# A change to a kernel

A Trainium2 kernel in raw Bass. Each change is traced through the code before it is run; then its result is given, and at the end why.

## The inputs

From the reference program:

~~~python
D_MODEL = 2048
BATCH = 1
SEQ = 256
DEPTH = 2
N_A_LAYERS = max(DEPTH // 2, 1)
N_B_LAYERS = DEPTH - N_A_LAYERS
SSM_EXPAND = 2
D_INNER = SSM_EXPAND * D_MODEL
SSM_HEAD_DIM = 64
SSM_HEADS = D_INNER // SSM_HEAD_DIM
SSM_GROUPS = 8
D_STATE = 128
D_CONV = 4
CHUNK = 128
GN = SSM_GROUPS * D_STATE
CONV_DIM = D_INNER + 2 * GN
D_IN_PROJ = D_INNER + CONV_DIM + SSM_HEADS
ATT_HEAD_DIM = 64
ATT_HEADS = D_MODEL // ATT_HEAD_DIM
KV_HEADS = 4
Q_PER_KV = ATT_HEADS // KV_HEADS
Q_WIDTH = ATT_HEADS * ATT_HEAD_DIM
KV_WIDTH = KV_HEADS * ATT_HEAD_DIM
WINDOW = 128
ROT_DIM = ATT_HEAD_DIM // 4
ROPE_THETA = 500000.0
ALPHA = (2.0 * DEPTH) ** 0.25
BETA = (8.0 * DEPTH) ** -0.25
EPS = 1e-5
DEPTH_2 = 1
N_MIXERS = 2
GRID_W = 64
NA_HEADS = 16
NA_HEAD_DIM = D_MODEL // NA_HEADS
WIN_H = 8
WIN_W = 16
ML_PROJ_FACTOR = 2
ML_INNER = ML_PROJ_FACTOR * D_MODEL
ML_HEADS = 4
ML_HEAD_DIM = ML_INNER // ML_HEADS
ML_QKV_BLOCK = 4
ML_CONV_K = 4
ML_CHUNK = 64
MLP_HIDDEN = 4 * D_MODEL
def setup_inputs(seed=0):
    out = dict(first_inputs(seed))
    for name, value in second_inputs(seed + 1).items():
        if name != "x":
            out[name + "_2"] = value
    return out
def setup_inputs(seed=0):
    import zlib
    import numpy as np
    out = dict(_drawn_inputs(seed))
    spreads = {}
    factors = {'a_conv_b': 5.252,
     'a_norm_w': 7.383,
     'kv_b': 8.0,
     'b_q_bias': 8.0,
     'b_sinks': 8.0,
     'norm_mix_2': 7.775,
     'norm_mlp_2': 9.415,
     'na_q_gain_2': 8.0,
     'na_k_gain_2': 8.0,
     'na_rel_bias_2': 2.903}
    for name, (base, spread) in spreads.items():
        noise = np.random.default_rng([zlib.crc32(name.encode()), seed]).standard_normal(out[name].shape)
        drawn = base * np.exp(spread * noise) if base else spread * noise
        out[name] = __import__('jax').numpy.asarray(drawn.astype(out[name].dtype))
    for name, factor in factors.items():
        out[name] = (out[name] * factor).astype(out[name].dtype)
    return out
~~~

## The kernel

This version passes the check below. Parts that the changes do not touch are left out, as marked.

~~~python
from contextlib import ExitStack
import numpy as np
import concourse.bass as bass
from concourse import mybir
P = 128
D = 2048
T = 256
NT = T // P
KT = D // P
ND = D // 512
D_INNER = 4096
NH_S = 64
NG = 8
HG = NH_S // NG
CONV_DIM = 6144
DT_COL = D_INNER + CONV_DIM
# ... lines 17 to 38 left out
I32 = mybir.dt.int32
# ... lines 40 to 47 left out
C_DSK = C_SINK + 32
NCOL = C_DSK + NH_S
K_ID, K_TRI, K_ATT, K_FREQ = 0, 128, 512, 896
NCON = 904
def plan():
    u = []
    def b(tag, w, col):
        return [("B", tag + (i,), w, 4 * i, col) for i in range(4)]
    def out_proj(g):
# ... lines 57 to 64 stand in the diff
        if g:
            u += b(("z", g), "a_w_in", g * 512)
            u += out_proj(g - 1)
    u += out_proj(NG - 1)
    u += b(("kv", 0), "kv_w", 0)
    gates = [("A", ("g", j, i), "b_w_in", D + j * 512 + i * P) for j in range(KVH) for i in range(4)]
    for j, n in enumerate((2, 2, 4, 8)):
        u += b(("q", j), "b_w_in", j * 512) + gates[:n]
        gates = gates[n:]
    for nb in range(ND):
# ... lines 75 to 78 left out
    for nb in range(ND):
        u += b(("no", nb), "na_w_o_2", nb * 512)
    for s in range(QT):
# ... lines 82 to 84 left out
        u += [("A", ("up", s, i), "mlp_w1_2", (16 * s + i) * P) for i in range(first, 16)]
        u += [("B", ("down", s, nb, i), "mlp_w2_2", 16 * s + 4 * i, nb * 512) for nb in range(ND) for i in range(4)]
    return u
def pieces12(x, n):
    out = []
    for _ in range(n):
        step = 2.0 ** (np.floor(np.log2(abs(x))) - 11)
        p = float(np.round(x / step) * step)
        out.append(p)
        x -= p
    return out
class Lines:
# ... lines 97 to 100 left out
    def sem(self, name):
        s = self.ctx.enter_context(self.nc.semaphore(name))
        self.n[name] = 0
        return (name, s)
    def put(self, eng, fn, after, sem=None, by=1):
        waits = {}
        for w in after:
            for name, s, v in (w if isinstance(w, list) else [w]):
                if v > waits.get(name, (s, 0))[1]:
                    waits[name] = (s, v)
        self.q[eng].append((fn, waits, sem, by))
        if sem is None:
            return []
        self.n[sem[0]] += by
        return [(sem[0], sem[1], self.n[sem[0]])]
    def run(self, eng, e):
        seen = {}
        for fn, waits, sem, by in self.q[eng]:
            for name, (s, v) in waits.items():
                if seen.get(name, 0) < v:
# ... lines 121 to 123 left out
            if sem is not None:
                r.then_inc(sem[1], by)
def stack_kernel(nc, wst, xT, xtok, pos, cols, rows, nabias, consts, out, dbg=None, upto=None):
# ... lines 127 to 129 left out
    NU = len(units)
    scratch = nc.dram_tensor("cum_scratch", [NH_S, T], F32, kind="Internal").ap()
    with ExitStack() as ctx:
        L = Lines(nc, ctx)
        def sb(name, shape, dt=F32):
            return ctx.enter_context(nc.sbuf_tensor(name, shape, dt))
        s_raw = [L.sem(f"s_raw{i}") for i in range(3)]
        s_hi, s_lo, s_mm = L.sem("s_hi"), L.sem("s_lo"), L.sem("s_mm")
        s_act, s_dve, s_pe, s_pool = L.sem("s_act"), L.sem("s_dve"), L.sem("s_pe"), L.sem("s_pool")
        s_out = L.sem("s_out")
        raw = sb("raw", [P, 3, 2048])
        whi = sb("whi", [P, 3, 2048], F32R)
        wlo = sb("wlo", [P, 3, 2048], F32R)
        A1h = sb("A1h", [P, KT, T], F32R)
        A1l = sb("A1l", [P, KT, T], F32R)
        A2h = sb("A2h", [P, KT, T], F32R)
        A2l = sb("A2l", [P, KT, T], F32R)
        XR = sb("XR", [P, NT, D])
        CO = sb("CO", [P, NCOL])
        KO = sb("KO", [P, NCON])
        SM = sb("SM", [P, 512])
        W = sb("W", [P, 11904])
        bank = [ctx.enter_context(nc.psum_tensor(f"bank{i}", [P, 512], F32)) for i in range(8)]
        def A(fn, *after):
            return L.put("act", fn, after, s_act)
        def V(fn, *after):
            return L.put("dve", fn, after, s_dve)
        def G(fn, *after):
            return L.put("pool", fn, after, s_pool)
        def M(fn, *after, sig=False):
            return L.put("pe", fn, after, s_pe if sig else None)
        def load_dma(dst, src, sem, *after):
            return L.put("sync", lambda e: e.dma_start(dst, src), after, sem, 16)
        def dma(dst, src, name, *after):
            return load_dma(dst, src, L.sem(name), *after)
        def act(out_, in_, func, *after, **kw):
            return A(lambda e: e.activation(out_, in_, func, **kw), *after)
        def tt(out_, a, b, op, *after):
            return V(lambda e: e.tensor_tensor(out_, a, b, op), *after)
        def ts(out_, a, s1, s2, op0, op1, *after):
            if s2 is None:
                return V(lambda e: e.tensor_scalar(out_, a, s1, None, op0), *after)
            return V(lambda e: e.tensor_scalar(out_, a, s1, s2, op0, op1), *after)
        def stt(out_, a, s, b, op0, op1, *after):
            return V(lambda e: e.scalar_tensor_tensor(out=out_, in0=a, scalar=s, in1=b, op0=op0, op1=op1), *after)
        def ttr(out_, a, b, scale, init, op0, op1, acc, *after):
            return V(lambda e: e.tensor_tensor_reduce(out=out_, in0=a, in1=b, scale=scale, scalar=init,
                                                      op0=op0, op1=op1, accum_out=acc), *after)
        def vcopy(out_, in_, *after):
            return V(lambda e: e.tensor_copy(out_, in_), *after)
        def transpose(out_, in_, *after, sig=False, n=P):
            return M(lambda e: e.transpose(out_, in_, KO[0:n, K_ID:K_ID + n]), *after, sig=sig)
# ... lines 182 to 186 left out
        S_COS = 8
        S_SIN = 40
        S_BN = 72
        S_MV = 120
        S_RS = 124
        S_NB = 126
        S_R2 = 128
        S_SS = 130
# ... lines 195 to 201 stand in the diff
        side_free = [[] for _ in range(5)]
        nxt_bank = [0]
        nxt_side = [0]
        def side_bank():
            nxt_side[0] += 1
            return nxt_side[0] % 5
        def main_bank():
# ... lines 209 to 215 stand in the diff
                                      *([hi_tok[u - 3], lo_tok[u - 3]] if u >= 3 else []))
        def hi(u):
            if u < NU and u not in hi_tok:
                s = u % 3
                hi_tok[u] = L.put("act", lambda e: e.activation(whi[:, s, :], raw[:, s, :], ACT.Copy),
                                  [raw_tok[u], mm_tok[u - 3]], s_hi)
        def lo(u):
            if u < NU and u not in lo_tok:
                s = u % 3
# ... lines 225 to 263 stand in the diff
            low = A1l[:, 4 * c:4 * c + 4, :].rearrange("p k t -> p (k t)")
            th = act(h, xs, ACT.Copy, xc_tok[c])
            tl = tt(low, xs, h, ALU.subtract, xc_tok[c], th)
# ... lines 267 to 282 stand in the diff
            s = u % 3
# ... lines 284 to 290 stand in the diff
                    mm(o, wl, ah[:, k, :], False, False)
                else:
                    mm_tok[u] = signalled(lambda e: e.matmul(o, wl, ah[:, k, :], start=False, stop=True))
            return [mm_tok[u]]
        def b_half(u, t, b, ah, al, kt0, toks, first, last, ks=range(4)):
            s = u % 3
            o = bank[b][:, :]
# ... lines 298 to 304 stand in the diff
                mm(o, low, wh, False, False)
                if k < 3:
                    mm(o, h, wl, False, False)
                else:
                    done = signalled(lambda e, o=o, h=h, wl=wl: e.matmul(o, h, wl, start=False, stop=last))
                    if t == 1:
                        mm_tok[u] = done
                    return done
        def add_to_residual(nb, t, b, done, scale=1.0):
            x = XR[:, t, nb * 512:(nb + 1) * 512]
            if scale == 1.0:
                k = tt(x, bank[b][:, :], x, ALU.add, done, xr_tok[t][nb])
            else:
                k = stt(x, x, scale, bank[b][:, :], ALU.mult, ALU.add, done, xr_tok[t][nb])
            main_free[b] = k
            xr_tok[t][nb] = k
        bn_tok = [[None] * ND for _ in range(NT)]
        def bn_piece(nb, t):
            bn_tok[t][nb] = V(lambda e: e.bn_stats(out=SM[:, S_BN + t * 24 + nb * 6:S_BN + t * 24 + nb * 6 + 6],
                                                   in_=XR[:, t, nb * 512:(nb + 1) * 512]), xr_tok[t][nb])
        ss_tok = [[None] * ND for _ in range(NT)]
        def square_piece(nb, t, junk, *after):
            ss_tok[t][nb] = act(junk, XR[:, t, nb * 512:(nb + 1) * 512], ACT.Square, xr_tok[t][nb], *after,
                                accum_out=SM[:, S_A + 4 * t + nb:S_A + 4 * t + nb + 1])
        def rms_rstd(t, dst, eps):
            k = V(lambda e: e.tensor_reduce(SM[:, S_SS + t:S_SS + t + 1], SM[:, S_A + 4 * t:S_A + 4 * t + 4],
# ... lines 331 to 333 left out
        tr_tok = [None] * ND
        class Turner:
# ... lines 336 to 340 left out
            def norm(self, n):
                if n < 2 * ND:
                    self.n_tok[n] = self.norm_piece(n // 2, n % 2)
            def turn(self, n):
# ... lines 345 to 347 left out
                for pr in range(2):
                    b = (2 * n + pr) % 5
                    for i in range(2):
                        f = (2 * pr + i) * P
                        pt = transpose(side[b][:, i * P:(i + 1) * P], self.src(t, c)[:, f:f + P], self.n_tok[n],
                                       side_free[b], t_ko, sig=True)
# ... lines 354 to 367 left out
            def halve(self, n):
                c, t = n // 2, n % 2
                tmp = self.tmp[t].rearrange("p (k c) -> p k c", k=4)
                h, low = A1h[:, 4 * c:4 * c + 4, t * P:(t + 1) * P], A1l[:, 4 * c:4 * c + 4, t * P:(t + 1) * P]
                th = act(h, tmp, ACT.Copy, self.e)
                tl = tt(low, tmp, h, ALU.subtract, th, self.e)
                self.free[t] = tl
                for k in range(4 * c, 4 * c + 4):
                    a1_tok[k][t] = th + tl
# ... lines 377 to 379 left out
            def quarter(self, c):
                if c >= ND:
                    return
                for pr in range(2):
# ... lines 384 to 397 left out
                    th = act(A1h[:, k:k + 2, :], tmp, ACT.Copy, e)
                    tl = tt(A1l[:, k:k + 2, :], tmp, A1h[:, k:k + 2, :], ALU.subtract, th, e)
                    self.free[pr] = tl
                    a1_tok[k] = a1_tok[k + 1] = [th + tl] * 2
                tr_tok[c] = pt
        def ln_stats(t):
            k = V(lambda e: e.bn_aggr(out=SM[:, S_MV + 2 * t:S_MV + 2 * t + 2],
# ... lines 405 to 408 left out
        def ln_chunk(c, t):
            x = XR[:, t, c * 512:(c + 1) * 512]
            if t == 1 or c == 0:
                k = ts(x, x, SM[:, S_MV + 2 * t:S_MV + 2 * t + 1], SM[:, S_RS + t:S_RS + t + 1],
                       ALU.subtract, ALU.mult, stat_tok[t], xr_tok[t][c])
            else:
# ... lines 415 to 417 left out
                k = act(x, x, ACT.Identity, stat_tok[t], mean_tok[0], xr_tok[t][c],
                        scale=SM[:, S_RS + t:S_RS + t + 1], bias=SM[:, S_NB + t:S_NB + t + 1])
            xr_tok[t][c] = k
# ... lines 421 to 423 left out
        def layernorm(g, b, wtmp, *after):
            return Turner(ln_chunk, lambda t, c: XR[:, t, c * 512:(c + 1) * 512], g, b, wtmp, *after)
        def affine_residual(layer, wrow, wjunk, *after):
            srow = [L.sem(f"s_row{layer}_{i}") for i in range(2)]
            junk_free = []
            ld = {}
            def rowload(c, *free):
                i = c % 2
                for n in range(2):
                    r = 2 * layer + n
                    ld[c] = load_dma(W[:, wrow + i * 1024 + n * 512:wrow + i * 1024 + (n + 1) * 512],
# ... lines 435 to 438 left out
            for c in range(ND):
# ... lines 440 to 443 left out
                for t in range(NT):
                    x = XR[:, t, c * 512:(c + 1) * 512]
                    m = tt(x, x, g_r, ALU.mult, ld[c], xr_tok[t][c], tr_tok[c])
                    m = tt(x, b_r, x, ALU.add, m)
                    xr_tok[t][c] = m
# ... lines 449 to 452 left out
                if c + 2 < ND:
                    rowload(c + 2, last)
                yield
            if wjunk is not None:
                for t in range(NT):
                    square_piece(ND - 1, t, W[:, wjunk:wjunk + 512], junk_free)
                    junk_free = ss_tok[t][ND - 1]
# ... lines 460 to 464 left out
        tri = KO[:, K_TRI:K_TRI + 384]
        xf = [W[:, W_XF + i * T:W_XF + (i + 1) * T] for i in range(6)]
        xf_tok = [[] for _ in range(6)]
        xf_free = [[] for _ in range(6)]
# ... lines 469 to 474 left out
        def conv(slot, g, tile):
            c0 = C_CONV + tile * 5
            def late(banks, done):
                ps = bank[banks[0]]
                k = act(xf[slot], ps[:, 0:T], ACT.Identity, done[0], xf_free[slot], t_co, x_staged,
                        scale=CO[:, c0 + 3:c0 + 4], bias=CO[:, c0 + 4:c0 + 5])
                for j in (1, 2, 3):
                    k = stt(xf[slot][:, j:], ps[:, 0:T - j], CO[:, c0 + 3 - j:c0 + 4 - j], xf[slot][:, j:],
                            ALU.mult, ALU.add, k, done[0])
                main_free[banks[0]] = k
# ... lines 485 to 487 left out
            return late
        def dt_stage(banks, done):
# ... lines 490 to 492 left out
            k = ts(z, bank[banks[0]][0:n, 0:T], CO[0:n, C_DTB:C_DTB + 1], None, ALU.add, ALU.bypass,
                   done[0], x_staged, t_co)
            main_free[banks[0]] = k
            ka = act(av, CO[0:n, C_ALOG:C_ALOG + 1], ACT.Exp, t_co)
# ... lines 497 to 501 left out
            k = V(lambda e: e.reciprocal(s, s), k)
            k = tt(s, s, u, ALU.mult, k)
            k = tt(s2, s, s, ALU.mult, k)
# ... lines 505 to 517 left out
            k1 = ts(dh, dh, QUANT, None, ALU.subtract, ALU.bypass, k1)
            k = tt(dl, dl, dh, ALU.subtract, k, k1)
            k1 = V(lambda e: e.tensor_tensor_scan(ch, dh, dh, 0.0, ALU.add, ALU.bypass), k1)
            k2 = V(lambda e: e.tensor_tensor_scan(cl, dl, dl, 0.0, ALU.add, ALU.bypass), k)
            cum_dram.append(dma(scratch, ch, "s_cumst", k1))
# ... lines 523 to 525 left out
            k3 = tt(dt, dt, u, ALU.mult, kd, k3)
            yield
            yield
            for i, (src, kk) in enumerate(((dt, k3), (a, k4), (ch, k1))):
                for t in range(NT):
                    o = side[1][:, (2 * i + t) * n:(2 * i + t + 1) * n]
                    pt = transpose(o, src[:, t * P:(t + 1) * P], kk, t_ko, side_free[1], sig=True, n=n)
# ... lines 533 to 535 left out
            dts_tok.append(k)
        def per_head(ap):
            return ap.unsqueeze(2).broadcast_to([P, HG, 64])
        def cum_load(g):
            if g < NG:
                cum_tok[g] = dma(W[:, W_CUM:W_CUM + 2048],
                                 scratch.rearrange("h t -> (h t)").unsqueeze(0)[:, g * 2048:(g + 1) * 2048]
                                 .partition_broadcast(P), f"s_cum{g}", cum_dram[0], cum_free[0], x_staged)
        cum_tok = {}
        cum_free = [[]]
        def ssd(g):
# ... lines 547 to 554 stand in the diff
                    c = W_DTS + 256 + g * HG + h
                    act(E[:, h * 384:h * 384 + T], cum[:, h * T:(h + 1) * T], ACT.Relu,
                        cum_tok[g], dts_tok[0], m_free[0], scale=-1.0, bias=W[:, c:c + 1])
                    dif[h] = act(E[:, h * 384 + T:(h + 1) * 384], cum[:, h * T + P:(h + 1) * T], ACT.Relu,
                                 scale=-1.0, bias=W[:, c + 64:c + 65])
                    cum_free[0] = dif[h]
            def decays(hh):
                e4 = E[:, hh * 1536:(hh + 1) * 1536]
                return act(e4, e4, ACT.Exp, dif[4 * hh + 3], scale=-1.0)
            def masked(hh, e):
                m = E[:, hh * 1536:(hh + 1) * 1536].rearrange("p (h c) -> p h c", h=4)
                return tt(m, m, mask_t.unsqueeze(1).broadcast_to([P, 4, 384]), ALU.mult, e, kcb)
# ... lines 567 to 574 left out
                return k
            def by_head(ap):
                return ap.rearrange("p (h c) -> p h c", h=HG)
            y = [W[:, W_Y + t * 512:W_Y + (t + 1) * 512] for t in range(NT)]
            for step_n in range(14 + late):
                differences(plan_dif.get(step_n, ()))
                if step_n == (7 if g == 1 else 3):
                    mm(side[4][:, 0:T], xf[0][:, 0:P], xf[1], True, True, xf_tok[0], xf_tok[1], side_free[4])
                    pt = mm(side[4][:, T:T + P], xf[0][:, P:T], xf[1][:, P:T], True, True, sig=True)
# ... lines 584 to 590 stand in the diff
                        for i in range(4):
                            px = transpose(side[2 + t][:, i * P:(i + 1) * P], xf[2 + i][:, t * P:(t + 1) * P],
                                           xf_tok[2 + i], side_free[2 + t], sig=True)
                    for i in range(4):
                        xf_free[2 + i] = px
                    xd_tok = []
                    for t in range(NT):
                        dtv = W[:, W_DTS + 64 * t + g * HG:W_DTS + 64 * t + (g + 1) * HG]
                        xd_tok.append(tt(by_head(W[:, W_XDT + t * 512:W_XDT + (t + 1) * 512]), by_head(side[2 + t][:, :]),
                                         per_head(dtv), ALU.mult, px, dts_tok[0], m_free[0]))
                elif step_n == 8:
                    for t in range(NT):
                        dk = CO[:, C_DSK + g * HG:C_DSK + (g + 1) * HG]
                        side_free[2 + t] = tt(by_head(W[:, W_XD + t * 512:W_XD + (t + 1) * 512]),
                                              by_head(side[2 + t][:, :]), per_head(dk), ALU.mult, px, y_free[0])
                if step_n == 7 + late:
                    e0 = decays(0)
                elif step_n == 8 + late:
# ... lines 609 to 611 left out
                elif step_n == 9 + late:
                    heads_out(0, m0)
                    m1 = cbm_free[0] = masked(1, e1)
                elif step_n == 10 + late:
                    py = m_free[0] = heads_out(1, m1)
                elif step_n == 11 + late:
                    yt = []
                    for t in range(NT):
                        eq = W[:, W_DTS + 128 + 64 * t + g * HG:W_DTS + 128 + 64 * t + (g + 1) * HG]
                        k = tt(by_head(y[t]), by_head(side[t][:, :]), per_head(eq), ALU.mult, py, yn_free[t])
                        side_free[t] = k
                        k = tt(y[t], y[t], W[:, W_XD + t * 512:W_XD + (t + 1) * 512], ALU.add, k, side_free[2 + t])
                        k = tt(y[t], y[t], zs[:, t, :], ALU.mult, k, zs_tok[t])
                        k = ttr(zs[:, t, :], y[t], y[t], 1.0 / 512, EPS, ALU.mult, ALU.add,
                                SM[:, S_T + 4 + t:S_T + 5 + t], k)
                        zs_free[t] = k
                        yt.append(k)
                    y_free[0] = k
                    kr = rsqrt(SM[:, S_T + 6:S_T + 8], SM[:, S_T + 4:S_T + 6], 2, yt[0], yt[1], t_mh)
                elif step_n == 12 + late:
                    for t in range(NT):
                        yt[t] = ts(y[t], y[t], SM[:, S_T + 6 + t:S_T + 7 + t], None, ALU.mult, ALU.bypass, kr)
                elif step_n == 13 + late:
                    for pr in range(2):
# ... lines 636 to 641 left out
                        nw = [CO[:, C_NORMW + g * 4 + i:C_NORMW + g * 4 + i + 1] for i in (2 * pr, 2 * pr + 1)]
                        kt = [4 * (g % 2) + 2 * pr, 4 * (g % 2) + 2 * pr + 1]
                        for i in range(2):
                            th = act(A2h[:, kt[i], :], bk[:, i * T:(i + 1) * T], ACT.Identity, pt, a2_free[g % 2],
                                     scale=nw[i])
                        for i in range(2):
                            tl = stt(A2l[:, kt[i], :], bk[:, i * T:(i + 1) * T], nw[i], A2h[:, kt[i], :],
                                     ALU.mult, ALU.subtract, th, a2_free[g % 2])
                        side_free[2 + pr] = tl
                        a2_tok[kt[0]] = a2_tok[kt[1]] = [th + tl] * 2
# ... lines 652 to 656 left out
        def rope_tables():
            pf = SM[:, S_T + 8:S_T + 10]
            k = vcopy(pf, SM[:, S_T:S_T + 2].bitcast(I32), t_pos)
            an = SM[:, S_T + 16:S_T + 32].rearrange("p (t f) -> p t f", t=NT)
            fr = KO[:, K_FREQ:K_FREQ + 8]
            for t in range(NT):
                k2 = ts(an[:, t, :], fr, pf[:, t:t + 1], None, ALU.mult, ALU.bypass, k, t_ko)
            r = SM[:, S_T + 16:S_T + 32]
            q = SM[:, S_T + 32:S_T + 48]
            qh = SMR[:, 0:16]
            qi = SM[:, S_T + 48:S_T + 64].bitcast(I32)
# ... lines 668 to 674 left out
            kl = tt(q, q, qh.bitcast(F32), ALU.subtract, k)
# ... lines 676 to 681 left out
            k = ts(q, q, 12582912.0, None, ALU.subtract, ALU.bypass, k)
# ... lines 683 to 695 left out
            rope_tok.append(ks + kc + k1 + k2)
# ... lines 697 to 699 left out
        def rope(x, nh, *after):
# ... lines 701 to 704 left out
            k1 = tt(u[:, :, :, 0:8], x16[:, :, :, 8:16], sn[:, :, :, 0:8], ALU.mult, rope_tok[0], rope_last[0], *after)
            k2 = tt(u[:, :, :, 8:16], x16[:, :, :, 0:8], sn[:, :, :, 8:16], ALU.mult)
            k = tt(x16, x16, cs, ALU.mult, k1, k2)
            rope_last[0] = tt(x16, x16, u, ALU.add, k)
# ... lines 709 to 721 left out
        s_qb = L.sem("s_qb")
        def start_attention():
            k = tr_tok[0]
            att["kvb"] = dma(W[:, W_KVB:W_KVB + 512], rows[5:6, 0:512].partition_broadcast(P), "s_kvb", k)
            att["qb"] = load_dma(W[:, W_QB:W_QB + 512], rows[4:5, 0:512].partition_broadcast(P), s_qb, k)
        def kv_evac(t):
            def f(b, done):
# ... lines 729 to 732 left out
                att["kd"][t] = tt(kd[:, t, :, 0, :], k_in, kb, ALU.add, done, att["kvb"])
                att["v"][t] = tt(vk[:, t, :, :], v_in, vb, ALU.add, done)
                main_free[b] = att["v"][t]
# ... lines 736 to 738 left out
        def k_turn():
# ... lines 740 to 742 left out
            for i in range(2):
# ... lines 744 to 748 left out
                att["kT"] = side_free[2 + i] = act(dst, side[2 + i][:, :], ACT.Copy, pt)
            att["kd_free"] = pt
        def q_evac(j, t):
            def f(b, done):
                att["q"][t] = tt(qtk[:, t, :], bank[b][:, :], W[:, W_QB:W_QB + 512], ALU.add, done, att["qb"],
                                 att["q_free"])
                main_free[b] = att["q"][t]
                if t == 1:
                    if j + 1 < KVH:
                        att["qb"] = load_dma(W[:, W_QB:W_QB + 512],
# ... lines 759 to 763 left out
        def attention(j):
            kq = rope(qtk.rearrange("p t (h c) -> p t h c", h=QPK), QPK, att["q"][0], att["q"][1])
            yield
            for i in range(2):
# ... lines 768 to 773 left out
                kT2 = side_free[bk] = act(dst, side[bk][:, :], ACT.Copy, pt, att["qT_free"], scale=0.125)
# ... lines 775 to 779 left out
            def scores(hh):
                for h in range(4 * hh, 4 * hh + 4):
# ... lines 782 to 787 left out
                    sink = CO[:, C_SINK + j * QPK + h:C_SINK + j * QPK + h + 1]
# ... lines 789 to 861 left out
        def g_evac(j, i):
            def late(banks, done):
# ... lines 864 to 869 left out
        def gated(j, i):
# ... lines 871 to 875 left out
            th = act(A2h[:, kk:kk + 2, :], two, ACT.Copy, k)
            tl = tt(A2l[:, kk:kk + 2, :], two, A2h[:, kk:kk + 2, :], ALU.subtract, th, k)
# ... lines 878 to 894 left out
        s_nb = [L.sem(f"s_nb{i}") for i in range(4)]
# ... lines 896 to 910 left out
        def na_evac(kind, j, t):
            def f(b, done):
                dst, free = {"nv": (nv[j % 2], na["v_free"][j % 2]), "nk": (nk, na["k_free"]),
                             "nq": (nq, na["q_free"])}[kind]
                k = act(dst[:, t, :], bank[b][:, :], ACT.Copy, done, free)
                main_free[b] = k
# ... lines 917 to 925 left out
        def side_norm(n, j):
# ... lines 927 to 929 left out
            x, xt, gain, kk, kg = ((nk, nkT, CO[:, C_KG:C_KG + 1], na["k"], t_co),
# ... lines 931 to 948 left out
            for t in range(NT):
# ... lines 950 to 952 left out
                kn.append(tt(xv, xv, r4.unsqueeze(2).broadcast_to([P, 4, P]), ALU.mult, k2))
# ... lines 954 to 965 left out
            na["xT", n] = k
        def neighbour(j):
            yield from side_norm(1, j)
            yield
            kkT, kqT = na["xT", 0], na["xT", 1]
# ... lines 971 to 973 left out
            def scores(h):
# ... lines 975 to 981 left out
                for t in range(NT):
# ... lines 983 to 986 left out
                    sm[h].append(k)
# ... lines 988 to 999 left out
            def normalised(h):
                r = SM[:, N_SUM2 + 2 * h:N_SUM2 + 2 * h + 2]
                kr = V(lambda e: e.reciprocal(r, r), ex[h])
# ... lines 1003 to 1012 left out
            def turn(h):
# ... lines 1014 to 1020 left out
                for kb in range(NT):
                    dst, src = PT[h % 2][:, kb * T:(kb + 1) * T], side[bk][:, kb * T:(kb + 1) * T]
                    r = SM[:, S_R2 + kb:S_R2 + kb + 1]
                    if h % 2 == 0:
                        ks.append(act(dst, src, ACT.Identity, pt, na["PT_free"][h % 2], scale=r))
                    else:
                        ks.append(ts(dst, src, r, None, ALU.mult, ALU.bypass, pt, na["PT_free"][h % 2]))
                side_free[bk] = ks[1]
                tr[h] = ks[0] + ks[1]
            def values(h):
# ... lines 1031 to 1037 left out
                th = act(A2h[:, kt, :], side[bk][:, 0:T], ACT.Copy, po)
                tl = tt(A2l[:, kt, :], side[bk][:, 0:T], A2h[:, kt, :], ALU.subtract, th)
                side_free[bk] = tl
                a2_tok[kt] = [th + tl] * 2
# ... lines 1042 to 1060 left out
        r_free = [[] for _ in range(4)]
        h_free = [[] for _ in range(4)]
# ... lines 1063 to 1065 left out
        def rms_chunk(c, t):
            x = XR[:, t, c * 512:(c + 1) * 512]
            r = SM[:, S_R2 + t:S_R2 + t + 1]
            free = tr_tok[c - 2] if c >= 2 else []
            if t == 1 or c == 0:
                return ts(xn(t, c), x, r, None, ALU.mult, ALU.bypass, stat_tok[t], xr_tok[t][c], free)
            return act(xn(t, c), x, ACT.Identity, stat_tok[t], xr_tok[t][c], free, scale=r)
        def upb_evac(t):
            hb = W[:, M_HB + t * 512:M_HB + (t + 1) * 512]
            def f(b, done):
                k = act(hb, bank[b][:, :], ACT.Relu, done)
                main_free[b] = k
                k = tt(hb, hb, hb, ALU.mult, k)
                def turned():
# ... lines 1080 to 1083 left out
                    h, low = A2h[:, 0:4, t * P:(t + 1) * P], A2l[:, 0:4, t * P:(t + 1) * P]
                    th = act(h, ps, ACT.Copy, pt)
                    tl = tt(low, ps, h, ALU.subtract, th)
                    side_free[t] = tl
                    for i in range(4):
                        a2_tok[i][t] = th + tl
                spawn(f"upb{t}", turned())
            return f
        def up_evac(i):
            def late(banks, done):
# ... lines 1094 to 1096 left out
                main_free[banks[0]] = k
                k = tt(hh, r, r, ALU.mult, k, h_free[i % 4])
                r_free[i % 4] = k
                def post():
                    th = act(A2h[:, i, :], hh, ACT.Copy, k)
                    tl = tt(A2l[:, i, :], hh, A2h[:, i, :], ALU.subtract, th)
                    h_free[i % 4] = tl
                    a2_tok[i] = [th + tl] * 2
                return post
            return late
        return_taps = []
        def tap(name, ap, *after):
# ... lines 1109 to 1115 stand in the diff
            for n in list(gens) if only is None else [n for n in only if n in gens]:
                try:
                    next(gens[n])
                except StopIteration:
                    del gens[n]
        def drain(name):
            if name in gens:
                for _ in gens.pop(name):
                    pass
        def handlers(tag):
            kind = tag[0]
            if kind == "dt":
                def late(banks, done):
                    spawn("dt", dt_stage(banks, done))
                    next(gens["dt"])
                return dict(acts="a1", late=late)
            if kind in ("B", "C", "x"):
                g = tag[1]
                slot = {"B": 0, "C": 1}.get(kind, 2 + tag[-1])
                tile = {"B": 32 + g, "C": 40 + g}.get(kind, 4 * g + tag[-1])
                h = dict(acts="a1", late=conv(slot, g, tile))
# ... lines 1137 to 1141 left out
            if kind == "z":
                def ev(t):
                    def f(b, done):
                        zs_tok[t] = act(zs[:, t, :], bank[b][:, :], ACT.Silu, done, zs_free[t], x_staged)
                        main_free[b] = zs_tok[t]
                    return f
                return dict(acts="a1", ev=ev, n=4)
            if kind == "ao":
                g, nb = tag[1], tag[2]
                def ev(t):
                    def f(b, done):
                        add_to_residual(nb, t, b, done, ALPHA if g == 0 else 1.0)
                        if nb == ND - 1 and t == 1:
# ... lines 1155 to 1157 left out
                return dict(acts="a2", kt0=4 * (g % 2), ev=ev, n=1, before=[f"ssd{g}"])
            if kind == "kv":
                h = dict(acts="a1", ev=kv_evac, n=4)
                if tag[-1] == 0:
                    h["pre"] = lambda: layernorm(CO[:, C_LNG0:C_LNG0 + 16], CO[:, C_LNB0:C_LNB0 + 16], W_S + 2048)
# ... lines 1163 to 1165 left out
            if kind == "q":
                j = tag[1]
                h = dict(acts="a1", ev=lambda t: q_evac(j, t), n=4)
                if tag[1:] == (0, 0):
                    h["start"] = lambda: spawn("aff0", affine_residual(0, W_S, None, tr_tok[ND - 1]))
                return h
            if kind == "g":
                return dict(acts="a1", late=g_evac(tag[1], tag[2]))
# ... lines 1174 to 1184 left out
            if kind in ("nv", "nk", "nq"):
                j = tag[1]
                h = dict(acts="a1", ev=lambda t: na_evac(kind, j, t), n=4)
                if tag == ("nv", 0, 0):
                    def pre():
                        k1 = tt(SM[:, S_G2N:S_G2N + 16], CO[:, C_LNG1:C_LNG1 + 16], CO[:, C_NMIX:C_NMIX + 16],
                                ALU.mult, t_co)
                        k2 = tt(SM[:, S_B2N:S_B2N + 16], CO[:, C_LNB1:C_LNB1 + 16], CO[:, C_NMIX:C_NMIX + 16],
                                ALU.mult, t_co)
                        return layernorm(SM[:, S_G2N:S_G2N + 16], SM[:, S_B2N:S_B2N + 16], N_PT, k1, k2)
                    h["pre"] = pre
                if tag == ("nv", 0, 1):
                    h["start"] = start_neighbour
                if tag == ("nv", 0, 3):
                    def aff():
                        yield from affine_residual(1, N_S, N_J, tr_tok[ND - 1])
# ... lines 1201 to 1203 left out
            if kind == "upb":
                h = dict(acts="a1", ev=upb_evac, n=4)
                if tag[-1] == 0:
                    h["pre"] = lambda: Turner(rms_chunk, xn, CO[:, C_NMLP:C_NMLP + 16], None, M_TMP)
                return h
            if kind == "up":
                return dict(acts="a1", late=up_evac(tag[2]))
            if kind == "down":
                sq, nb = tag[1], tag[2]
                def ev(t):
                    def f(b, done):
                        add_to_residual(nb, t, b, done)
                        if sq == QT - 1:
                            load_dma(out[t][:, nb * 512:(nb + 1) * 512], XR[:, t, nb * 512:(nb + 1) * 512], s_out,
                                     xr_tok[t][nb])
# ... lines 1219 to 1222 left out
        def stats_post(nb, t, which):
            class Post:
                def __call__(self):
                    if which == "ln":
                        bn_piece(nb, t)
                    elif nb == ND - 1:
                        x = XR[:, t, nb * 512:(nb + 1) * 512]
                        c = S_A + 4 * t + nb
                        ss_tok[t][nb] = ttr(W[:, N_J:N_J + 512], x, x, 1.0, 0.0, ALU.mult, ALU.add,
                                            SM[:, c:c + 1], xr_tok[t][nb], junk_last[0])
# ... lines 1233 to 1236 left out
                def more(self):
                    if nb == ND - 1:
# ... lines 1239 to 1246 left out
        for u in range(NU):
            kind, tag = units[u][0], units[u][1]
            h = handlers(tag)
            nxt = handlers(units[u + 1][1]) if u + 1 < NU else {}
            a, toks = ((A1h, A1l), a1_tok) if h["acts"] == "a1" else ((A2h, A2l), a2_tok)
            posts = [f() for f in pending]
            pending = []
            if "pre" in h:
# ... lines 1255 to 1260 left out
                hi(u + 2)
# ... lines 1262 to 1264 left out
                b_half(u, 0, nblk[0], *a, 0, toks, True, False, ks=(0,))
                turner.turn(1)
                b_half(u, 0, nblk[0], *a, 0, toks, True, False, ks=(1, 2, 3))
                turner.halve(1)
                lo(u + 1)
                turner.quarter(1)
                turner.norms(2)
                b_half(u, 1, nblk[1], *a, 0, toks, True, False)
                lo(u + 2)
                load(u + 4)
# ... lines 1275 to 1285 stand in the diff
            for n in h.get("before", ()):
                drain(n)
            if "start" in h:
                h["start"]()
            if kind == "A":
                b = main_bank()
                done = a_unit(u, b, *a, toks)
                pending.append(lambda h=h, b=b, done=done: h["late"]([b], done))
            else:
# ... lines 1295 to 1298 left out
                kt0 = h.get("kt0", 4 * i)
                first, last = i == 0, i == n - 1
                if u == 0:
                    for k in range(4):
                        for t in range(NT):
                            b_half(u, t, nblk[t], *a, kt0, toks, first, last, ks=(k,))
                else:
                    done0 = b_half(u, 0, nblk[0], *a, kt0, toks, first, last)
                    if last:
                        p = h["ev"](0)(nblk[0], done0)
                        if p:
# ... lines 1310 to 1315 stand in the diff
                    elif tag[0] == "no" and tag[1] == 0:
                        step([f"na{KVH - 1}"])
                    elif turner:
                        turner.quarter(i + 1)
                        turner.norms(i + 2)
                        lo(u + 2)
                    done1 = b_half(u, 1, nblk[1], *a, kt0, toks, first, last)
                    if last:
# ... lines 1324 to 1330 stand in the diff
            p = f()
            if p:
                p()
        for n in list(gens):
            drain(n)
        tap("xr", XR[:, :, :], *[xr_tok[t][nb] for t in range(NT) for nb in range(ND)])
        tap("a2h", A2h[:, :, :].bitcast(F32), *[x for k in a2_tok for x in k])
        tap("a2l", A2l[:, :, :].bitcast(F32), *[x for k in a2_tok for x in k])
        if L.n["s_out"]:
            return_taps.append([(s_out[0], s_out[1], L.n["s_out"])])
        for n in return_taps:
            L.put("sync", lambda e: e.nop(), [n])
        blk = ctx.enter_context(nc.Block())
        @blk.sync
        def _(e):
            L.run("sync", e)
        @blk.scalar
        def _(e):
            L.run("act", e)
        @blk.vector
        def _(e):
            L.run("dve", e)
        @blk.gpsimd
        def _(e):
            L.run("pool", e)
        @blk.tensor
        def _(e):
            L.run("pe", e)
def layout(i):
    def f(a):
        return np.asarray(a)
    weights = {n: f(i[n]).reshape(f(i[n]).shape[-2:]) for n in
               ("a_w_in", "a_w_out", "kv_w", "b_w_in", "b_w_out", "na_w_qkv_2", "na_w_o_2", "mlp_w1_2", "mlp_w2_2")}
    units = plan()
    wst = np.zeros((len(units), P, 2048), np.float32)
    for n, u in enumerate(units):
        w = weights[u[2]]
        if u[0] == "A":
            c = u[3]
            m = min(P, w.shape[1] - c)
            wst[n].reshape(P, KT, P)[:, :, :m] = w[:, c:c + m].reshape(KT, P, m).transpose(1, 0, 2)
        else:
            k, c = u[3], u[4]
            wst[n].reshape(P, 4, 512)[...] = w[k * P:(k + 4) * P, c:c + 512].reshape(4, P, 512).transpose(1, 0, 2)
    x = f(i["x"])[0]
    xT = x.T.reshape(KT, P, T).transpose(1, 0, 2).reshape(P, KT * T)
    xtok = x.reshape(NT, P, D).transpose(1, 0, 2)
    pos = f(i["positions"])[0].reshape(NT, P).T
    cols = np.zeros((P, NCOL), np.float32)
# ... lines 1380 to 1382 left out
    for c, v in ((C_LNG0, ln_g[0]), (C_LNB0, ln_b[0]), (C_LNG1, ln_g[1]), (C_LNB1, ln_b[1]),
                 (C_NMIX, f(i["norm_mix_2"])[0]), (C_NMLP, f(i["norm_mlp_2"])[0])):
        cols[:, c:c + 16] = fcols(v)
    cols[:, C_NORMW:C_NORMW + 32] = fcols(f(i["a_norm_w"])[0])
    cv = cols[:, C_CONV:C_CONV + 240].reshape(P, 48, 5)
    cv[:, :, 0:4] = f(i["a_conv_w"])[0].reshape(4, 48, P).transpose(2, 1, 0)
    cv[:, :, 4] = fcols(f(i["a_conv_b"])[0])
    cols[0:NH_S, C_DTB] = f(i["a_dt_bias"])[0]
    cols[0:NH_S, C_ALOG] = f(i["a_log"])[0]
    cols[:, C_QG] = f(i["na_q_gain_2"])[0]
    cols[:, C_KG] = f(i["na_k_gain_2"])[0]
    cols[:, C_SINK:C_SINK + 32] = f(i["b_sinks"])[0][None, :]
    cols[:, C_DSK:C_DSK + NH_S] = f(i["a_d"])[0][None, :]
# ... lines 1396 to 1419 left out
    arrays = {"wst": wst, "xT": xT, "xtok": xtok, "pos": pos, "cols": cols, "rows": rows, "nabias": nab, "consts": con}
# ... lines 1421 to 1433 left out
~~~

## The check

Each version is built for the chip and then run in the instruction-level simulator with its race detector on. The run must end, and the outputs must be finite and agree with the reference within bounds. A version can fail by a data race, a semaphore race, a deadlock, NaN or inf, wrong values, a read of memory that it has not written, or a refusal by the build. The simulator fills memory that was never written with NaN and refuses most reads of bytes that still belong to an earlier tile. The race detector takes semaphore waits and drains, with what follows from them, as order. Queue order serves between TensorE's matmuls and transposes, except in the row-tile case below; on another engine it does not order a compute instruction's write after an earlier compute instruction's read, whatever the distance. It also counts as data races, when nothing orders them, two engines on one PSUM bank and 32-partition quadrant, reads included; two matmuls from different row tiles of one tiling mode into one bank and quadrant; and two Pool instructions in which different Q7 cores both read or both write the same 16 partitions, the cores being counted from each operand's start partition. A wait on an engine's compute instruction covers its earlier compute instructions. Most reads of SBUF or PSUM bytes last written under another tensor's name are refused, padding included.

## Change 1, to the kernel above

~~~diff
--- before.py
+++ after.py
@@ -57,8 +57,8 @@
         return [("B", ("ao", g, nb), "a_w_out", 4 * g, nb * 512) for nb in range(ND)]
     for g in range(NG):
         if g == 0:
-            u += b(("z", g), "a_w_in", 0)
-            u.append(("A", ("dt",), "a_w_in", DT_COL))
+            z = b(("z", g), "a_w_in", 0)
+            u += z[:3] + [("A", ("dt",), "a_w_in", DT_COL)] + z[3:]
         u.append(("A", ("B", g), "a_w_in", B_COL + g * P))
         u.append(("A", ("C", g), "a_w_in", C_COL + g * P))
         u += [("A", ("x", g, i), "a_w_in", X_COL + g * 512 + i * P) for i in range(4)]
@@ -195,7 +195,6 @@
         S_A = 132
         S_G2N, S_B2N = 160, 176
         S_T = 192
-        S_MH16 = 144
         N_SUM2 = 248 + 4
         main_free = [[], [], []]
         side = [bank[3 + i] for i in range(5)]
@@ -209,7 +208,7 @@
             b = nxt_bank[0] % 3
             nxt_bank[0] += 1
             return b
-        raw_tok, hi_tok, lo_tok, mm_tok = {}, {}, {}, {}
+        raw_tok, hi_tok, lo_tok, mm_tok, w_tok = {}, {}, {}, {}, {}
         def load(u):
             if u < NU:
                 raw_tok[u] = load_dma(raw[:, u % 3, :], wst[u], s_raw[u % 3],
@@ -225,39 +224,27 @@
                 lo_tok[u] = L.put("dve", lambda e: e.tensor_tensor(wlo[:, s, :], raw[:, s, :], whi[:, s, :],
                                                                    ALU.subtract),
                                   [raw_tok[u], hi_tok[u], mm_tok[u - 3]], s_lo)
+                w_tok[u] = [hi_tok[u] + lo_tok[u]] * 4
         t_mh = V(lambda e: e.memset(SM[:, S_MH:S_MH + 8], -0.5))
-        t_mh16 = V(lambda e: e.memset(SM[:, S_MH16:S_MH16 + 16], -0.5))
         a1_tok = [[[], []] for _ in range(KT)]
         a2_tok = [[[], []] for _ in range(KT)]
-        first_piece = []
         s_x0 = [L.sem(f"s_x0_{k}") for k in range(4)]
-        s_w0 = [L.sem(f"s_w0_{k}") for k in range(4)]
-        xs_tok, w0_tok = [], []
-        for k in range(4):
-            xs_tok.append(load_dma(W[:, k * T:(k + 1) * T], xT[:, k * T:(k + 1) * T], s_x0[k]))
-            w0_tok.append(load_dma(raw[:, 0, k * 512:(k + 1) * 512], wst[0][:, k * 512:(k + 1) * 512], s_w0[k]))
-        xc_tok = [None]
-        x_staged = []
-        for c in (1, 2, 3):
-            xc_tok.append(dma(W[:, c * 1024:(c + 1) * 1024], xT[:, c * 1024:(c + 1) * 1024], f"s_ld_x{c}"))
-            if c < 3:
-                load(c)
-        t_ko = dma(KO[:, :], consts, "s_ld_ko")
-        t_co = dma(CO[:, :], cols, "s_ld_co")
-        t_pos = dma(SM[:, S_T:S_T + 2].bitcast(I32), pos, "s_ld_pos")
-        for k in range(4):
-            x_in = W[:, k * T:(k + 1) * T]
-            th = act(A1h[:, k, :], x_in, ACT.Copy, xs_tok[k])
-            w_in, wh, wl = (b[:, 0, k * 512:(k + 1) * 512] for b in (raw, whi, wlo))
-            hw = L.put("act", lambda e, o=wh, i=w_in: e.activation(o, i, ACT.Copy), [w0_tok[k]], s_hi)
-            tl = tt(A1l[:, k, :], x_in, A1h[:, k, :], ALU.subtract, xs_tok[k], th)
-            lw = L.put("dve", lambda e, o=wl, i=w_in, h=wh: e.tensor_tensor(o, i, h, ALU.subtract),
-                       [w0_tok[k], hw], s_lo)
-            a1_tok[k] = [th + tl] * 2
-            first_piece.append(hw + lw)
-        hi_tok[0], lo_tok[0] = hw, lw
-        mm_tok[-1] = mm_tok[-2] = mm_tok[-3] = []
-        load(3)
+        s_w = [[L.sem(f"s_w{u}_{k}") for k in range(4)] for u in range(4)]
+        xs_tok, w_piece = [], {}
+        def load_piece(u, k):
+            w_piece[u, k] = load_dma(raw[:, u % 3, k * 512:(k + 1) * 512], wst[u][:, k * 512:(k + 1) * 512], s_w[u][k],
+                                     *([hi_tok[u - 3], lo_tok[u - 3]] if u >= 3 else []))
+        def split_piece(u, k, high=True, low=True):
+            w_in, wh, wl = (b[:, u % 3, k * 512:(k + 1) * 512] for b in (raw, whi, wlo))
+            if high:
+                hi_tok[u] = L.put("act", lambda e: e.activation(wh, w_in, ACT.Copy), [w_piece[u, k], mm_tok[u - 3]],
+                                  s_hi)
+            if low:
+                lo_tok[u] = L.put("dve", lambda e: e.tensor_tensor(wl, w_in, wh, ALU.subtract),
+                                  [w_piece[u, k], hi_tok[u], mm_tok[u - 3]], s_lo)
+                w_tok.setdefault(u, []).append(hi_tok[u] + lo_tok[u])
+        def load_x(c):
+            xc_tok[c] = dma(W[:, c * 1024:(c + 1) * 1024], xT[:, c * 1024:(c + 1) * 1024], f"s_ld_x{c}")
         def stage_x(c):
             xs = W[:, c * 1024:(c + 1) * 1024]
             h = A1h[:, 4 * c:4 * c + 4, :].rearrange("p k t -> p (k t)")
@@ -267,16 +254,41 @@
             for k in range(4 * c, 4 * c + 4):
                 a1_tok[k] = [th + tl] * 2
             x_staged.extend(th + tl)
-        stage_x(1)
-        hi(1)
-        lo(1)
-        load(4)
-        stage_x(2)
+        mm_tok[-1] = mm_tok[-2] = mm_tok[-3] = []
+        xc_tok, x_staged = {}, []
+        for k in range(4):
+            xs_tok.append(load_dma(W[:, k * T:(k + 1) * T], xT[:, k * T:(k + 1) * T], s_x0[k]))
+            load_piece(0, k)
+        for c in (1, 2):
+            load_x(c)
+            for k in range(4):
+                load_piece(c, k)
+        load_x(3)
+        for k in range(4):
+            x_in = W[:, k * T:(k + 1) * T]
+            th = act(A1h[:, k, :], x_in, ACT.Copy, xs_tok[k])
+            split_piece(0, k, low=False)
+            tl = tt(A1l[:, k, :], x_in, A1h[:, k, :], ALU.subtract, xs_tok[k], th)
+            split_piece(0, k, high=False)
+            a1_tok[k] = [th + tl] * 2
+        for k in range(4):
+            load_piece(3, k)
+        for c in (1, 2):
+            stage_x(c)
+            for k in range(4):
+                split_piece(c, k)
+            load(c + 3)
+            if c == 1:
+                t_ko = dma(KO[:, :], consts, "s_ld_ko")
+                t_co = dma(CO[:, :], cols, "s_ld_co")
+                t_pos = dma(SM[:, S_T:S_T + 2].bitcast(I32), pos, "s_ld_pos")
+        stage_x(3)
         xr_tok = [[None] * ND for _ in range(NT)]
-        for t in range(NT):
-            tk = dma(XR[:, t, :], xtok[:, t, :], f"s_ld_xr{t}")
-            for nb in range(ND):
-                xr_tok[t][nb] = tk
+        def load_residual():
+            for t in range(NT):
+                tk = dma(XR[:, t, :], xtok[:, t, :], f"s_ld_xr{t}")
+                for nb in range(ND):
+                    xr_tok[t][nb] = tk
         def signalled(fn, after=()):
             return L.put("pe", fn, after, s_mm)
         def a_unit(u, b, ah, al, toks):
@@ -284,7 +296,7 @@
             o = bank[b][:, 0:T]
             for k in range(KT):
                 wh, wl = whi[:, s, k * P:(k + 1) * P], wlo[:, s, k * P:(k + 1) * P]
-                w = [hi_tok[u], lo_tok[u]] + toks[k] + ([main_free[b]] if k == 0 else [])
+                w = [w_tok[u][k // 4]] + toks[k] + ([main_free[b]] if k == 0 else [])
                 mm(o, wh, ah[:, k, :], k == 0, False, *w)
                 mm(o, wh, al[:, k, :], False, False)
                 if k < KT - 1:
@@ -298,7 +310,7 @@
             for k in ks:
                 h, low = ah[:, kt0 + k, t * P:(t + 1) * P], al[:, kt0 + k, t * P:(t + 1) * P]
                 wh, wl = whi[:, s, k * 512:(k + 1) * 512], wlo[:, s, k * 512:(k + 1) * 512]
-                w = ([hi_tok[u], lo_tok[u]] if u else [first_piece[k]]) + [toks[kt0 + k][t]]
+                w = [w_tok[u][k], toks[kt0 + k][t]]
                 if k == 0 and first:
                     w.append(main_free[b])
                 mm(o, h, wh, first and k == 0, False, *w)
@@ -547,8 +559,8 @@
             cum = W[:, W_CUM:W_CUM + 2048]
             E = W[:, W_E:W_E + 3072]
             dif = {}
-            late = {0: 3, 1: 2}.get(g, 0)
-            plan_dif = {0: {7: (0, 1), 8: (2, 3), 9: (4, 5), 10: (6, 7)}, 1: {7: (0, 1, 2), 8: (3, 4, 5), 9: (6, 7)}}.get(
+            late = {0: 2, 1: 2}.get(g, 0)
+            plan_dif = {0: {6: (0, 1), 7: (2, 3), 8: (4, 5), 9: (6, 7)}, 1: {7: (0, 1, 2), 8: (3, 4, 5), 9: (6, 7)}}.get(
                 g, {1: (0,), 2: (1,), 3: (2,), 4: (3,), 5: (4, 5), 6: (6, 7)})
             def differences(heads):
                 for h in heads:
@@ -584,7 +596,7 @@
                     xf_free[0] = xf_free[1] = pt
                     kcb = tt(mask_t, side[4][:, 0:384], tri, ALU.mult, pt, t_ko, cbm_free[0])
                     side_free[4] = kcb
-                if step_n == 4 and g == 0:
+                if step_n == 3 and g == 0:
                     cum_load(0)
                 if step_n == 7:
                     for t in range(NT):
@@ -1109,7 +1121,6 @@
             if dbg and name in dbg:
                 return_taps.append(dma(dbg[name], ap, "s_dbg_" + name, *after))
         gens = {}
-        state = {}
         def spawn(name, gen):
             gens[name] = gen
         def step(only=None):
@@ -1275,11 +1286,14 @@
                 load(u + 5)
                 step()
                 continue
+            if u == 1:
+                for k in range(4):
+                    split_piece(3, k)
             hi(u + 2)
             if "pre" not in nxt and not (turner and tag[-1] < 3):
                 lo(u + 2)
-            if u == 0:
-                stage_x(3)
+            if u == 6:
+                load_residual()
             for p in posts:
                 if p:
                     p()
@@ -1310,6 +1324,8 @@
                             p()
                             if "pre" in nxt:
                                 p.more()
+                        if tag == ("z", 1, 3):
+                            step(["ssd0"])
                         if "pre" in nxt:
                             turner = nxt["pre"]()
                             turner.norm(0)
@@ -1324,7 +1340,7 @@
                         pending.append(lambda h=h, b=nblk[1], done=done1: h["ev"](1)(b, done))
                         if "pre" not in nxt:
                             turner = None
-            if "pre" not in nxt:
+            if "pre" not in nxt and u:
                 load(u + 5)
             step()
         for f in pending:
~~~

### Trace

1. Hunks in order.
 - `plan`: unit order becomes z0, z1, z2, dt, z3 (units 0 to 4); B stays at 5, C at 6, x at 7 to 10.
 - `S_MH16` (SM columns 144 to 159) and its memset go.
 - `w_tok` is added; `lo(u)` fills it with four equal entries.
 - The prologue loads units 0 to 3 in 512-column pieces on `s_w[u][k]` (16 semaphores, formerly four `s_w0`), stages all of x, and issues `load(4)` and `load(5)`.
 - `load_residual` is deferred to `u == 6`.
 - `a_unit` and `b_half` wait on `w_tok`.
 - `ssd(0)`: `late` 3 to 2, `plan_dif` one step earlier, `cum_load(0)` at step 3.
 - `state` goes.
 - Main loop: `split_piece(3, k)` at `u == 1`, an extra `step(["ssd0"])` at z(1,3), and no `load(5)` at `u == 0`.

2. Raw slots. Unit 3 reuses slot 0: `load_piece(3, k)` waits `hi_tok[0], lo_tok[0]`, called after the k loop, so both are the fourth piece's tokens (s_hi 4, s_lo 4), which cover pieces 0 to 2. `load(4)` into slot 1 follows the four `split_piece(1, k)`, and `load(5)` into slot 2 follows those of unit 2. At u=1, `load(6)` waits for `hi_tok[3]` and `lo_tok[3]`, set at the top of that trip. `load(5)` at u=0 is skipped because the prologue issued it. No unit is loaded twice or missed.

3. Split slots. Units 0, 1 and 2 are first writers of whi and wlo, with `mm_tok[-3..-1] = []`. `split_piece(3, k)` writes slot 0 after `mm_tok[0]`, set by the t=1, k=3 matmul of unit 0. Does the high write also follow the vector read of whi in `lo` of unit 0? That matmul waited on `w_tok[0][k]`, which includes `lo_tok[0]`, so it does. At u=1, `hi(3)` and `lo(3)` find their keys present and do nothing. At u=2, `hi(4)` finds `raw_tok[4]`; at u=3, `hi(5)` finds `raw_tok[5]`; at u=4, `hi(6)` finds `raw_tok[6]`.

4. Pieces against matmul reads. In `b_half`, k reads columns k*512 onward and waits `w_tok[u][k]`, the same piece. In `a_unit`, k reads k*128 onward and waits entry k//4: k=0 gives piece 0, k=7 gives piece 1, k=15 gives piece 3. Unit 3 is now dt, an A unit, and its list has four entries by u=1. The low half of unit 0 is issued with `high=False`, when `hi_tok[0]` is piece k's token. Correct.

5. Semaphores. Each `s_w[u][k]` has one DMA and reaches 16 once. `s_raw[1]` starts with unit 4; unit 7 waits for `hi_tok[4]`, so increments do not mix. The Trainium skill (DMA page) asks for one semaphore per in-flight slot, which is kept. Twelve more are added; the printed code names a few dozen in all, well below 256.

6. Deadlock. Can the sync queue block itself? Pieces of units 0 to 2 and all x loads carry no wait; piece 3 needs splits that depend only on them; `load(4)` needs stage_x(1), whose load is earlier. Every `put` takes only tokens of earlier puts, so the trace order satisfies all waits.

7. dt inside the z group. z holds banks 0 and 1, and the third `main_bank()` gives dt bank 2; B then gets bank 0, C bank 1, x0 bank 2, as before. The lines that allocate `nblk` are left out, but the A branch does not assign it. Bank 2 is a separate bank, so by the Trainium skill (PSUM page) its first matmul clears no z bits.
 z(0) evacuates at u=4 and u=5; `main_free[0]` and `main_free[1]` are set before B at 5 and C at 6. dt's late runs at u=4 and frees bank 2 well before x0.

8. x staging. `x_staged` is complete before the loop, so dt and zs see all of it. One dt line lacks it: `ka = act(av, CO[...], ACT.Exp, t_co)`. Formerly the scalar queue had passed z(0)'s waits on `x_staged` first; now dt's late precedes z's `ev(0)`. Could `av` overlap x chunk 3, still read by the vector engine? The scalar engine has by then waited on `mm_tok[2]`, which covers chunks 0 to 2 only. The line giving `av` an address is left out, so this stays a modest open risk; the printed lines show no overlap.

9. Residual. `xr_tok` holds None until u=6. Its first printed readers are the ao(0) units. Counting: g=1 has B 11, C 12, x 13 to 16, z 17 to 20, ao 21 to 24. The load at 6 precedes them, and XR has no earlier writer in print.

10. ssd0 timing. The spawn line is left out. zs of g=0 must be read before z(1) evacuates at 20, and the x transposes must follow x(0,3)'s late at 11; with old `late` 3, these put step 0 at the end of u=4 or 5. With 5, step n falls at u=5+n. New `cum_load(0)` is at step 3, u=8; dt has advanced once in late and at u=4 to 8, six times. Old step 4, u=9, with dt from u=5: also six. `dts_tok[0]` at step 6 shifts likewise. So `cum_dram[0]` and `dts_tok[0]` exist as before. If step 0 is at 4, the comparison is equally shifted.

11. Decays with late=2. Differences fill heads 0 to 7 at steps 6 to 9. `decays(0)` at 9 uses `dif[3]` from step 7; the second half, at step 10, needs `dif[7]` from step 9, and `differences` runs first in each trip. Step 11 sets `cbm_free` after `heads_out(0, m0)` is issued with its defined m0. No name is used early.

12. ssd0 beside ssd1, using step 0 at u=5 and u=11. ssd0 step 12 sets `m_free` at u=17; ssd1 step 7 uses it at 18. ssd0 step 13 sets `y_free` and `zs_free` at 18; ssd1 step 8 writes W_XD at 19, and z(1) `ev(0)` writes zs at 20.
 The extra step at z(1,3) runs ssd0 step 15: transposes into `side[2 + pr]`. ssd1 step 7 filled those banks at 18; are they still unread? Step 8 at 19 read them and replaced `side_free[2 + t]`. The middle of unit 20 is after that, and ssd1's next step follows it. Under step 0 at 4 and 10, step 15 falls at the end of u=19 and ssd1 step 8 at 18, still before it.
 W_Y of ssd0 is not rewritten until ssd1 step 13. A2 tokens are set before ao(0); `drain("ssd0")` handles whatever remains.

13. Removed names. `first_piece`, `w0_tok`, `S_MH16`, `t_mh16` and `state` have no surviving use in the printed lines; the printed `rsqrt` call takes `t_mh`. `t_ko`, `t_co` and `t_pos` are assigned at c=1 before any reader is traced.

14. Weighing. The riskiest new access is the piecewise rewrite of whi and wlo slot 0 for unit 3, closed by `mm_tok[u - 3]` and the matmuls' `w_tok` waits. The next is ssd0's early transposes into side banks 2 and 3, closed by `side_free`, which ssd1 step 8 has set. The one residue is the unseen address of `av` in step 8, possible rather than shown. The forecast is that the version passes.

Verdict before the run: it passes the check (chance of passing: 80 in 100).

### Result

The version passed the check.

## Why change 1 passed

A near version failed with a semaphore race:

~~~text
SemaphoreRace: SP (I-61) increments semaphore 115:s_w0 from 16 to 32 and is not ordered after Activation (I-1243)'s wait for it >= 16, which can be met by SP (I-53) (incremented it to 16) and also by this update: on hardware the wait may pass after either.
~~~

From that version to this one:

~~~diff
--- before.py
+++ after.py
@@ -230,8 +230,8 @@
         a2_tok = [[[], []] for _ in range(KT)]
         s_x0 = [L.sem(f"s_x0_{k}") for k in range(4)]
-        s_w = [L.sem(f"s_w{k}") for k in range(4)]
+        s_w = [[L.sem(f"s_w{u}_{k}") for k in range(4)] for u in range(4)]
         xs_tok, w_piece = [], {}
         def load_piece(u, k):
-            w_piece[u, k] = load_dma(raw[:, u % 3, k * 512:(k + 1) * 512], wst[u][:, k * 512:(k + 1) * 512], s_w[k],
+            w_piece[u, k] = load_dma(raw[:, u % 3, k * 512:(k + 1) * 512], wst[u][:, k * 512:(k + 1) * 512], s_w[u][k],
                                      *([hi_tok[u - 3], lo_tok[u - 3]] if u >= 3 else []))
         def split_piece(u, k, high=True, low=True):
~~~

The riskiest place is the new piece loads. `load_piece` for units 0, 1 and 2 passes an empty wait list (only `u >= 3` adds `hi_tok[u - 3], lo_tok[u - 3]`), so the sync queue issues all twelve with nothing between them and the consumers' waits.

`s_w = [[L.sem(f"s_w{u}_{k}") ...` gives each of the 16 loads its own semaphore, which rises to 16 once; the waits in `split_piece` can be met by that load alone.

The near version had `s_w[k]`, shared by units 0 to 3. Its message names `s_w0`: I-53 takes it to 16 and I-61 to 32, the latter not ordered after Activation's wait for 16. Likely these are `load_piece(0, 0)`, `load_piece(1, 0)` and the wait in `split_piece(0, 0)`.

By the checker's rule an increment that a wait did not count races only when it is ordered neither after the wait nor after the increments that the wait counted; here it is ordered after neither. The Trainium skill's DMA page gives the chip's reason: sixteen engines finish independently, so with two loads in flight on one semaphore, early completions of the second can fill the count. It asks for one semaphore per in-flight slot. A wrong result on a chip was not run.

The trace in hindsight. The forecast was right. Step 5 decided it: "Each `s_w[u][k]` has one DMA and reaches 16 once" is exactly what the near version lacked. Steps 7, 8, 10 and 11 rest partly on left-out lines: the allocation of `nblk`, the address of `av`, the spawn of `ssd0`, and the second `decays`. The pass shows that the checker found no fault in these under the simulated run, including the possible overlap of `av` with x chunk 3; it gives no address for `av` and proves nothing about the chip.

To carry over. When a load is split into pieces that are issued ahead without waits, check that no two loads possibly in flight share a semaphore on which a consumer waits for the earlier count.
